# A change to a kernel

A Trainium2 kernel in Tile. Each change is traced through the code before it is run; then its result is given, and at the end why.

## The inputs

From the reference program:

~~~python
D_MODEL = 1024
BATCH = 1
SEQ = 256
DEPTH = 2
N_HEADS = 16
HEAD_DIM = D_MODEL // N_HEADS
ROPE_DIM = HEAD_DIM // 4
ROPE_THETA = 500000.0
ATTN_SCALE = HEAD_DIM ** -0.5
DILATED_PAIRS = ((128, 1), (512, 4), (2048, 16))
N_DIL = len(DILATED_PAIRS)
BAND_BLOCK = 128
MOBA_BLOCK = 256
MOBA_TOPK = 3
MOBA_QCHUNK = 128
D_FF = 2816
CONV_WIDTH = 3
RMS_EPS = 1e-6
N_LAYERS_A = (DEPTH + 1) // 2
N_LAYERS_B = DEPTH // 2
kernel_name = "hybrid_dilated_moba_convffn"
_drawn_inputs = setup_inputs
def setup_inputs(seed: int = 0) -> dict:
    key = jax.random.key(seed)
    ks = jax.random.split(key, 16)
    hd_all = N_HEADS * HEAD_DIM
    def w(k, shape, fan_in):
        return jax.random.normal(k, shape, jnp.float32) * fan_in ** -0.5
    def gain(k, shape):
        return 1.0 + 0.1 * jax.random.normal(k, shape, jnp.float32)
    return {
        'x': jax.random.normal(ks[0], (BATCH, SEQ, D_MODEL), jnp.float32),
        'attn_norm': gain(ks[1], (DEPTH, D_MODEL)),
        'a_w_qkv': w(ks[2], (N_LAYERS_A, D_MODEL, 3 * N_DIL * hd_all), D_MODEL),
        'a_q_norm': gain(ks[3], (N_LAYERS_A, N_DIL, HEAD_DIM)),
        'a_k_norm': gain(ks[4], (N_LAYERS_A, N_DIL, HEAD_DIM)),
        'a_w_o': w(ks[5], (N_LAYERS_A, hd_all, D_MODEL), hd_all),
        'b_w_qkv': w(ks[6], (N_LAYERS_B, D_MODEL, 3 * hd_all), D_MODEL),
        'b_q_norm': gain(ks[7], (N_LAYERS_B, HEAD_DIM)),
        'b_k_norm': gain(ks[8], (N_LAYERS_B, HEAD_DIM)),
        'b_w_o': w(ks[9], (N_LAYERS_B, hd_all, D_MODEL), hd_all),
        'ffn_norm': gain(ks[10], (DEPTH, D_MODEL)),
        'ffn_w_up': w(ks[11], (DEPTH, D_MODEL, 2 * D_FF), D_MODEL),
        'ffn_conv_w': w(ks[12], (DEPTH, CONV_WIDTH, 2 * D_FF), CONV_WIDTH),
        'ffn_conv_b': 0.01 * jax.random.normal(ks[13], (DEPTH, 2 * D_FF), jnp.float32),
        'ffn_w_down': w(ks[14], (DEPTH, D_FF, D_MODEL), D_FF),
    }
def setup_inputs(seed=0):
    import zlib
    import numpy as np
    out = dict(_drawn_inputs(seed))
    spreads = {}
    factors = {'a_q_norm': 2.836,
     'a_k_norm': 2.823,
     'b_q_norm': 3.488,
     'b_k_norm': 3.897,
     'ffn_conv_b': 5.261}
    for name, (base, spread) in spreads.items():
        noise = np.random.default_rng([zlib.crc32(name.encode()), seed]).standard_normal(out[name].shape)
        drawn = base * np.exp(spread * noise) if base else spread * noise
        out[name] = __import__('jax').numpy.asarray(drawn.astype(out[name].dtype))
    for name, factor in factors.items():
        out[name] = (out[name] * factor).astype(out[name].dtype)
    return out
~~~

## The kernel

This version passes the check below. Parts that the changes do not touch are left out, as marked.

~~~python
from contextlib import ExitStack
import numpy as np
import concourse.bass as bass
import concourse.tile as tile
from concourse import mybir
from concourse.masks import make_identity
from concourse._compat import with_exitstack
F32 = mybir.dt.float32
F32R = mybir.dt.float32r
I32 = mybir.dt.int32
AF = mybir.ActivationFunctionType
ALU = mybir.AluOpType
AX = mybir.AxisListType
P = 128
D = 1024
S = 256
NH = 16
HD = 64
NG = 3
DFF = 2816
NFB = DFF // P
PK = 8 + 128 + 128 + 2 * 8 * NFB
EPS = 1e-6
HS = 4
SW = HS * HD
NSEC = NH // HS
NEG = -1.0e30
PAIRS = ((128, 1), (512, 4), (2048, 16))
RAW, WB, QB, TB, AHEAD = 6, 8, 5, 6, 5
WARM, GN = 8, 16
LATE = 12
PUMPS = (0, 0, 0, 1, 1, 1, 1, 1, 1, 1, 1, 1, 1, 0, 1, 1)
PART_TURNS = 80
PART = {"step_C": 0, "step_A": 1, "step_T": 2, "transpose": 3}, {"step_A": 0, "step_C": 1}
PLANS = (14, 24), (14, 20), (16, 24)
LATER = (0, 1), (2, 3)
C_TURN = (34, 30, 33)
V_TURN = {3: (0, 2), 1: (0, 3)}
OUT_UNITS = ((0, 0), (0, 1), (1, 0), (1, 1), (0, 2), (1, 2), (0, 3), (1, 3))
OUT_ORDER = (((1, (0, 0), (0, 1)), (1, (1, 0), (1, 1), (0, 2)), (2, (0, 3)), (0, (1, 2)), (1, (0, 4)), (0, (0, 5)), (0, (0, 6)),
              (0, (0, 7)), (0, (1, 3)), (1, (1, 4)), (1, (1, 5)), (0, (1, 6)), (0, (1, 7))),
             ((1, (0, 0)), (1, (0, 1)), (1, (0, 2)), (1, (0, 3)), (1, (1, 0)), (1, (0, 4)), (1, (0, 5)), (1, (0, 6)), (1, (0, 7)), (1, (1, 1)),
              (1, (1, 2)), (1, (1, 3)), (1, (1, 4)), (1, (1, 5)), (0, (1, 6)), (0, (1, 7))))
def r32(ap):
    return ap.bitcast(F32)
class Stream:
    def __init__(self, nc, pool, srcs):
        self.nc, self.pool, self.srcs = nc, pool, srcs
        self.raw, self.parts = [], []
        self.taken = self.free = self.done = 0
        self.gone = set()
    def load(self, n=RAW):
        while len(self.raw) < min(len(self.srcs), self.done + n):
            src = self.srcs[len(self.raw)]
            t = self.pool.tile(list(src.shape), F32, name="raw", bufs=RAW)
            if len(src.shape) > 3 and src.shape[2] > 1:
                for i in range(src.shape[1]):
                    self.nc.sync.dma_start(t[:, i], src[:, i])
            else:
                self.nc.sync.dma_start(t, src)
            self.raw.append(t)
    def half(self, k):
        i, h = divmod(k, 2)
        raw = self.raw[i]
        if h == 0:
            self.parts.append([self.pool.tile(list(raw.shape), F32R, name=n, bufs=WB) for n in ("whi", "wlo")])
        hi, lo = self.parts[i]
        if i == 0:
            self.nc.scalar.activation(hi[:, h, 0], raw[:, h, 0], AF.Copy)
            self.nc.vector.tensor_copy(hi[:, h, 1], raw[:, h, 1])
        else:
            self.nc.scalar.activation(hi[:, h], raw[:, h], AF.Copy)
        self.nc.vector.tensor_sub(lo[:, h], raw[:, h], r32(hi[:, h]))
        if h == 1:
            self.done += 1
            self.load()
    def start(self, n=1):
        for _ in range(n):
            if len(self.parts) < min(len(self.srcs), self.free + WB):
                raw = self.raw[len(self.parts)]
                hi = self.pool.tile(list(raw.shape), F32R, name="whi", bufs=WB)
                lo = self.pool.tile(list(raw.shape), F32R, name="wlo", bufs=WB)
                self.nc.scalar.activation(hi, raw, AF.Copy)
                self.parts.append((hi, lo))
    def finish(self, n=WB, end=None):
        while self.done < (len(self.parts) if end is None else end) and n > 0:
            n -= 1
            hi, lo = self.parts[self.done]
            self.nc.vector.tensor_sub(lo, self.raw[self.done], r32(hi))
            self.done += 1
            self.load()
    def pump(self, n=1):
        self.start(n)
        self.finish()
    def take(self, n):
        while len(self.parts) < self.taken + n:
            k = len(self.parts)
            self.pump()
            assert len(self.parts) > k
        self.taken += n
        self.finish(self.taken - self.done)
        return [(i, *self.parts[i]) for i in range(self.taken - n, self.taken)]
    def release(self, *units):
        self.gone.update(u[0] for u in units)
        while self.free in self.gone:
            self.free += 1
@with_exitstack
def trunk_kernel(ctx, tc, x, a_w_qkv, a_w_o, b_w_qkv, b_w_o, ffn_norm, ffn_w_up, ffn_w_down, pack, mask_a, mask_b,
                 x_t, out):
    nc = tc.nc
    cp = ctx.enter_context(tc.tile_pool(name="cp", bufs=1))
    wp = ctx.enter_context(tc.tile_pool(name="wp", bufs=1))
    bp = ctx.enter_context(tc.tile_pool(name="bp", bufs=1))
    sp = ctx.enter_context(tc.tile_pool(name="sp", bufs=1))
    ps = ctx.enter_context(tc.tile_pool(name="ps", bufs=1, space=bass.MemoryType.PSUM))
    ctx.enter_context(tc.manual_schedule())
    def qkv_cols(w, k0, nk, c0, n, stride):
        row = w.shape[1]
        return bass.AP(tensor=w.tensor, offset=w.offset + k0 * P * row + c0,
                       ap=[[row, P], [P * row, nk], [stride, n], [1, SW]])
    def qkv_units(w, ng):
        h3 = ng * NH * HD
        for sec in range(NSEC):
            opening = ng == 3 and sec == 0
            if opening:
                yield from (bass.AP(tensor=w.tensor, offset=w.offset + k * P * w.shape[1],
# ... lines 127 to 137 left out
    def out_units(w):
        wv = w.rearrange("(k p) n -> p k n", p=P)
        for n, u in OUT_UNITS:
            yield wv[:, 2 * u:2 * u + 2, n * 512:(n + 1) * 512]
    NPAIR = NFB // 2
    NT = 3
    def downs_after(f, j, e):
        bs = (2 * f - 4, 2 * f - 3)
        if not e or f not in range(2, NPAIR - NT + 2):
            return ()
        return bs[j:j + 1] if f > 2 else bs if j else ()
# ... lines 149 to 161 left out
    ws = Stream(nc, wp, [u for l, (q, ng, o) in enumerate(((a_w_qkv[0], NG, a_w_o[0]), (b_w_qkv[0], 1, b_w_o[0])))
                         for it in (qkv_units(q, ng), out_units(o), ffn_units(l)) for u in it])
    now = [0]
    first, pre, mid, post = {}, {}, {}, {}
    def at(table, dt, fn, *args):
        table.setdefault(now[0] + dt, []).append((fn, args))
    def turn(fn, pump=2, crowded=False):
        t = now[0]
        end = len(ws.parts) if t >= LATE else None
        n = min(pump, 1 if len(ws.parts) - ws.taken >= AHEAD else 2)
        if not crowded:
            ws.start(n)
        for f, a in first.pop(t, ()):
            f(*a)
        ws.finish(1, end)
        for f, a in pre.pop(t, ()):
            f(*a)
        if crowded:
            ws.start(n)
        ws.finish(end=end)
        if fn is not None:
            fn()
        late = post.pop(t, [])
        order = PART[t >= PART_TURNS]
        late.sort(key=lambda fa: order.get(fa[0].__name__, len(order)))
        for f, a in late:
            f(*a)
        now[0] += 1
    xg = cp.tile([P, GN + 2 * D], F32, name="xr")
    gn = xg[:, 0:GN].rearrange("p (l k) -> p l k", l=2)
    xr = xg[:, GN:].rearrange("p (c n) -> p c n", c=2)
    x_T = xg[:, GN:].rearrange("p (k t) -> p k t", t=S)
    def warm_table(func):
        nc.scalar.activation(sp.tile([P, 1], F32, name="wt", bufs=1), ones, func)
    def gain_row(l):
        g = cp.tile([P, D], F32, name="gain", bufs=1)
        nc.gpsimd.dma_start(g, ffn_norm[l:l + 1, :].to_broadcast([P, D]))
        return g
    def load_T(k, nk):
        cols = slice(GN + k * S if k else 0, GN + (k + nk) * S)
        nc.sync.dma_start(xg[:, cols], x_t[:, cols])
    load_T(0, 1)
    plain = bp.tile([P, 512], F32, name="qk", bufs=5)
    nc.vector.memset(plain[:, 0:P], 1.0)
    warm = ps.tile([P, 512], F32, name="S", bufs=4)
    for i in range(WARM):
        nc.tensor.matmul(warm[:, 0:P], plain[:, 0:P], plain[:, 0:P], start=True, stop=True)
    ident = cp.tile([P, P], F32, name="ident")
    make_identity(nc, ident)
    ones = cp.tile([P, 1], F32, name="ones")
    nc.gpsimd.memset(ones, 1.0)
    mhalf = cp.tile([P, 2 * HS], F32, name="mhalf")
# ... lines 214 to 218 left out
    pk = cp.tile([P, PK], F32, name="pk")
    nc.sync.dma_start(pk[:, 0:264], pack[:, 0:264])
    mA = cp.tile([P, 768], F32, name="mA")
    mB = cp.tile([P, 384], F32, name="mB")
# ... lines 223 to 226 left out
    CG = cp.tile([P, 2, 4, 2, 16], F32, name="CG")
    SG = cp.tile([P, 2, 4, 2, 16], F32, name="SG")
    gqk = cp.tile([P, 4], F32, name="gqk")
    def gain_tables(l, eng):
        tab, m0, m1 = ((tabs[0], 0, 6), (tabs[1], 6, 8))[l]
        for c in range(2):
            n = m1 - m0
            g = gbf[:, m0:m1]
            o = CG[:, c].rearrange("p g j d -> p (g j) d")[:, m0:m1]
            eng.tensor_mul(o, tab[:, c, 0:1, :].to_broadcast([P, n, 16]), g)
            o = SG[:, c].rearrange("p g j d -> p (g j) d")[:, m0:m1]
            eng.tensor_mul(o[:, :, 0:8], tab[:, c, 1:2, 0:8].to_broadcast([P, n, 8]), g[:, :, 8:16])
            eng.tensor_mul(o[:, :, 8:16], tab[:, c, 1:2, 8:16].to_broadcast([P, n, 8]), g[:, :, 0:8])
    def key_gains():
        nc.gpsimd.tensor_mul(gqk, gcol[:, 0, :], gcol[:, 1, :])
        nc.gpsimd.tensor_scalar(gqk, gqk, HD ** -0.5, None, op0=ALU.mult)
        nc.gpsimd.memset(gqk[0:16, :], HD ** -0.5)
        nc.gpsimd.memset(gqk[64:80, :], HD ** -0.5)
    def rsqrt_pool(ssq, scale, eps, keep=None, eng=nc.gpsimd):
        n = ssq.shape[-1]
        v = sp.tile([P, 2 * HS], F32, name="rs_v", bufs=2)[:, 0:n]
        eng.tensor_scalar(v, ssq, scale, eps, op0=ALU.mult, op1=ALU.add)
        y = sp.tile([P, 2 * HS], F32, name="rs_y", bufs=4)[:, 0:n] if keep is None else keep
        nc.gpsimd.tensor_tensor(y, v, mhalf[:, 0:n], op=ALU.pow)
        return y
    class Norm:
        def __init__(self, dst, c):
            self.dst, self.c = dst, c
            self.acc = sp.tile([P, 2], F32, name="nacc", bufs=2)
        def square(self, h):
            junk = sp.tile([P, 512], F32, name="sq", bufs=2)
            nc.scalar.activation(junk, xr[:, self.c, h * 512:(h + 1) * 512], AF.Square,
                                 accum_out=self.acc[:, h:h + 1])
        def flip(self, src, name="acc", bufs=3):
            t = ps.tile([P, 512], F32, name=name, bufs=bufs)
            for k in range(4):
                nc.tensor.transpose(t[:, k * P:(k + 1) * P], src[:, k * P:(k + 1) * P], ident)
            return t
    class FullNorm(Norm):
        def __init__(self, dst, c, gain):
            super().__init__(dst, c)
            self.gain = gain
        def scale(self):
            ssq = sp.tile([P, 1], F32, name="rn_s", bufs=4)
            nc.gpsimd.tensor_add(ssq, self.acc[:, 0:1], self.acc[:, 1:2])
            r = rsqrt_pool(ssq, 1.0 / D, EPS, sp.tile([P, 1], F32, name="rn_r", bufs=4))
            self.xn = []
            for h in range(2):
                xn = bp.tile([P, 512], F32, name="qk", bufs=5)
                sl = slice(h * 512, (h + 1) * 512)
                nc.vector.scalar_tensor_tensor(xn, xr[:, self.c, sl], r, self.gain[:, sl], op0=ALU.mult, op1=ALU.mult)
                self.xn.append(xn)
        def transpose(self, h):
            split_T(self.dst, h * 4, 4, self.c, self.flip(self.xn[h]))
    class LateNorm(Norm):
        def __init__(self, dst, c, gain):
            super().__init__(dst, c)
            self.gain = gain
        def scale(self):
            self.ssq = sp.tile([P, 1], F32, name="rn_s", bufs=4)
            nc.gpsimd.tensor_add(self.ssq, self.acc[:, 0:1], self.acc[:, 1:2])
            self.offset()
            self.factor()
        def offset(self):
            self.eps = sp.tile([P, 1], F32, name="rn_e", bufs=4)
            nc.gpsimd.tensor_scalar(self.eps, self.ssq, EPS / D, EPS * EPS, op0=ALU.mult, op1=ALU.add)
        def factor(self):
            self.r = rsqrt_pool(self.ssq, 1.0 / D, EPS, sp.tile([P, 1], F32, name="rn_r", bufs=4))
        def transpose(self, h):
            xg = bp.tile([P, 512], F32, name="qk", bufs=5)
            t = self.flip(xr[:, self.c, h * 512:(h + 1) * 512], "S", 4)
            g = self.gain[:, h * 4:h * 4 + 4, None].to_broadcast([P, 4, P])
            nc.vector.tensor_mul(xg.rearrange("p (k t) -> p k t", t=P), t.rearrange("p (k t) -> p k t", t=P), g)
            split_T(self.dst, h * 4, 4, self.c, xg)
    class FirstNorm:
        def __init__(self, dst, gain):
            self.dst, self.gain, self.sq = dst, gain, []
            self.ssq, self.e = (sp.tile([P, 2], F32, name=n, bufs=1) for n in ("rn_s2", "rn_e2"))
        def split(self, k):
            hi, lo, g = self.dst[:, k, 0], self.dst[:, k, 1], self.gain[:, k:k + 1]
            nc.scalar.activation(hi, x_T[:, k], AF.Copy, scale=g)
            nc.vector.scalar_tensor_tensor(lo, x_T[:, k], g, r32(hi), op0=ALU.mult, op1=ALU.subtract)
        def square(self, k):
            sq = bp.tile([P, 2, S], F32, name="qk", bufs=5)
            nc.scalar.activation(sq, x_T[:, k:k + 2], AF.Square)
            self.sq.append(sq)
            if k % 4:
                a, b = self.sq[-2:]
                nc.vector.tensor_add(a, a, b)
                if k == 6:
                    nc.vector.tensor_add(self.sq[0], self.sq[0], a)
        def fold(self):
            nc.vector.tensor_add(self.sq[0][:, 0], self.sq[0][:, 0], self.sq[0][:, 1])
        def sums(self):
            acc = ps.tile([P, 512], F32, name="S", bufs=4)
            for c in range(2):
                nc.tensor.matmul(acc[:, c:c + 1], self.sq[0][:, 0, c * P:(c + 1) * P], ones, start=True, stop=True)
            nc.scalar.activation(self.ssq, acc[:, 0:2], AF.Copy)
            nc.gpsimd.tensor_scalar(self.e, self.ssq, EPS / D, EPS * EPS, op0=ALU.mult, op1=ALU.add)
        def factors(self):
            self.rt = rsqrt_pool(self.ssq, 1.0 / D, EPS, sp.tile([P, 2], F32, name="rn_r2", bufs=1))
        def of(self, c):
            return FirstChunk(self, c)
    class FirstChunk:
        def __init__(self, both, c):
            self.both, self.c = both, c
            self.eps = both.e[:, c:c + 1]
        @property
        def r(self):
            return self.both.rt[:, self.c:self.c + 1]
    def split_T(dst, k0, nk, c, src_ps, spread=False):
        if spread:
            d = dst[:, k0:k0 + nk].rearrange("p k j (i a c) -> p j c k a i", a=2, c=2)[:, :, c]
            hi, lo = d[:, 0], d[:, 1]
            s = src_ps[:, 0:nk * P].rearrange("p (k a i) -> p k a i", a=2, i=64)
        else:
            cs = slice(c * P, (c + 1) * P)
            hi, lo = dst[:, k0:k0 + nk, 0, cs], dst[:, k0:k0 + nk, 1, cs]
            s = src_ps[:, 0:nk * P].rearrange("p (k t) -> p k t", t=P)
        nc.scalar.activation(hi, s, AF.Copy)
        nc.vector.tensor_sub(lo, s, r32(hi))
    def new_T():
        return cp.tile([P, 8, 2, S], F32R, name="xT", bufs=2)
    def new_acc():
        return ps.tile([P, 512], F32, name="acc", bufs=3)
    def mm3(acc, T, k, c, hi, lo, first, last):
        cs = slice(c * P, (c + 1) * P)
        nc.tensor.matmul(acc, T[:, k, 0, cs], hi, start=first, stop=False)
        nc.tensor.matmul(acc, T[:, k, 1, cs], hi, start=False, stop=False)
        nc.tensor.matmul(acc, T[:, k, 0, cs], lo, start=False, stop=last)
    def attention(xT, norms, ng, g0, mask):
        dil = ng == 3
        moff = 3 * P if dil else P
        aT = new_T()
        def product(done, bank=None):
            box = {}
            def part(c, u):
                def go():
                    if c == 0:
                        box[u] = ws.take(2)
                    if u == 0:
                        box["acc", c] = new_acc() if bank is None or c else ps.tile([P, 512], F32, name=bank, bufs=4)
                    for i, (_, hi, lo) in enumerate(box[u]):
                        if i == 1:
                            for f, a in mid.pop(now[0], ()):
                                f(*a)
                        for kk in range(2):
# ... lines 374 to 381 left out
            for c in range(2):
                for u in (0, 2):
                    yield part(c, u)
        def opening(dones):
            accs = []
            def part(k):
                def go():
                    if k == 0:
                        accs.extend([new_acc(), new_acc()] if g == 0 else
                                    [new_acc(), ps.tile([P, 512], F32, name="O", bufs=1)] for g in range(2))
                    unit, = ws.take(1)
                    for g in range(2):
                        if g == 1:
                            for f, a in mid.pop(now[0], ()):
                                f(*a)
                        hi, lo = (w[:, g].rearrange("p j n -> p (j n)") for w in unit[1:])
                        for i, w in ((0, hi), (1, hi), (0, lo)):
                            for c in range(2):
                                nc.tensor.matmul(accs[g][c], xT[:, k, i, c * P:(c + 1) * P], w,
                                                 start=(k == 0 and i == 0 and w is hi), stop=(k == 7 and w is lo))
                    ws.release(unit)
                    if k == 7:
# ... lines 404 to 407 left out
            for k in range(8):
                yield part(k)
        def qk_block(sec, g, res, rq):
            res.append(None)
            def done(c, acc, late=None):
                qk = bp.tile([P, 512], F32, name="qk", bufs=5)
                if late is None:
                    squares(acc, c, qk)
                nc.scalar.activation(qk, acc, AF.Copy)
                if late is not None:
                    at(post, late, squares, qk, c, qk)
            def squares(src, c, qk):
                sq = sp.tile([P, 512], F32, name="sq", bufs=2)
                nc.scalar.activation(sq, src, AF.Square)
                at(first, 1, head_sums, c, qk, sq)
            def head_sums(c, qk, sq):
                ssq = sp.tile([P, 8], F32, name="qssq", bufs=2)
                nc.vector.tensor_reduce(ssq, sq.rearrange("p (h d) -> p h d", d=HD), axis=AX.X, op=ALU.add)
                t4 = qk.rearrange("p (j h d) -> p j h d", j=2, d=HD)
                ra = sp.tile([P, 2, HS, 16], F32, name="ra", bufs=1)
                rb = sp.tile([P, 2, HS, 16], F32, name="rb", bufs=1)
                cg = CG[:, c, g0 + g]
                sg = SG[:, c, g0 + g]
                nc.vector.tensor_mul(ra, t4[:, :, :, 0:16], cg[:, :, None, :].to_broadcast([P, 2, HS, 16]))
                rs = rsqrt_pool(ssq, 1.0 / HD, norms[c].eps, eng=nc.vector)
                for lo_, hi_ in ((0, 8), (8, 0)):
                    nc.vector.tensor_mul(rb[:, :, :, lo_:lo_ + 8], t4[:, :, :, hi_:hi_ + 8],
                                         sg[:, :, None, lo_:lo_ + 8].to_broadcast([P, 2, HS, 8]))
                nc.vector.tensor_add(t4[:, :, :, 0:16], ra, rb)
                at(first, 1, factors, c, qk, rs)
            def factors(c, qk, rs):
                h0 = 0 if dil else HS
                if not dil:
                    rq[c] = rs
                t3 = qk.rearrange("p (h d) -> p h d", d=HD)[:, h0:]
                nc.vector.tensor_mul(t3, t3, rs[:, h0:, None].to_broadcast([P, 8 - h0, HD]))
                at(post, 2 if dil and sec == 0 else 1, transpose, c, qk)
            def transpose(c, qk):
                if c == 0:
                    if dil and g > 0:
                        res[g] = [bp.tile([P, 2, 2, P], F32R, name="t0", bufs=TB) for _ in range(2)]
                    elif dil:
                        res[g] = [bp.tile([P, 2, 2, S], F32R, name="kT", bufs=QB) for _ in range(2)]
                    else:
                        res[g] = (bp.tile([P, 2, 2, P], F32R, name="t0", bufs=TB),
                                  bp.tile([P, 2, 2, P], F32R, name="t0", bufs=TB),
                                  bp.tile([P, 2, 2, S], F32R, name="kT", bufs=QB))
                tp = ps.tile([P, 512], F32, name="S", bufs=4) if dil and sec == 0 and g < 2 else new_acc()
                for i in range(4):
                    nc.tensor.transpose(tp[:, i * P:(i + 1) * P], qk[:, i * P:(i + 1) * P], ident)
                q = tp[:, 0:2 * P].rearrange("p (r t) -> p r t", r=2)
                k = tp[:, 2 * P:4 * P].rearrange("p (r t) -> p r t", r=2)
                gk = gqk[:, g0 + g:g0 + g + 1]
                cs = slice(c * P, (c + 1) * P)
                copies, subs = [], []
                def plain(t0):
                    copies.extend(((r32(t0[:, 0]), q, 1.0), (r32(t0[:, 1]), k, gk)))
                def split(hi, lo, src, scale):
                    copies.append((hi, src, 1.0 if scale is None else scale))
                    subs.append((hi, lo, src, scale))
                if dil and g > 0:
                    plain(res[g][c])
                elif dil:
                    qT, kT = res[g]
                    split(kT[:, :, 0, cs], kT[:, :, 1, cs], k, gk)
                    split(qT[:, 0, :, cs], qT[:, 1, :, cs], q, None)
                else:
                    t0, q1, kT = res[g]
                    split(kT[:, :, 0, cs], kT[:, :, 1, cs], k, gk)
                    if c == 0:
                        plain(t0)
                    else:
                        split(q1[:, 0], q1[:, 1], q, None)
                for o, src, scale in copies:
                    nc.scalar.activation(o, src, AF.Copy, scale=scale)
                at(first, 1, second_parts, subs)
            def second_parts(subs):
                for hi, lo, src, scale in subs:
                    if scale is None:
                        nc.vector.tensor_sub(lo, src, r32(hi))
                    else:
                        nc.vector.scalar_tensor_tensor(lo, src, scale, r32(hi), op0=ALU.mult, op1=ALU.subtract)
            return done
        def new_v():
            return bp.tile([P, 2, SW], F32, name="v2", bufs=4)
        def v_first(res):
            def done(c, acc):
                rt = norms[c].r
                t = res[c][1] if res[c] else new_v()
                res[c] = [bp.tile([P, SW], F32, name="v1", bufs=4), t]
                nc.scalar.activation(res[c][0], acc[:, 0:SW], AF.Copy, scale=rt)
                for a in range(2):
                    r = slice(a * 64, (a + 1) * 64)
                    nc.scalar.activation(t[r, a], acc[r, SW:2 * SW], AF.Copy, scale=rt[r])
            yield from product(done)
        def v_last(both):
            def done(c, acc):
                rt = norms[c].r
                if not dil:
                    t = new_v()
                    nc.scalar.activation(t, acc.rearrange("p (s n) -> p s n", s=2), AF.Copy, scale=rt)
                for i, res in enumerate(both):
                    if not dil:
                        res[c] = [t[:, i]]
                        continue
                    if not res[c]:
                        res[c] = [None, new_v()]
                    t = res[c][1]
                    for a in range(2):
                        r = slice(a * 64, (a + 1) * 64)
                        nc.scalar.activation(t[64 - a * 64:128 - a * 64, a], acc[r, i * SW:(i + 1) * SW], AF.Copy,
                                             scale=rt[r])
            yield from product(done)
        O, weights, starts = {}, {}, []
        def step_A(sec, c, heads, qkT, v, rq):
            n = 3 * P if dil else (c + 1) * P
            cs = slice(c * P, (c + 1) * P)
            banks = [ps.tile([P, 512], F32, name="S", bufs=4) for _ in range(len(heads) if dil else 2)]
            place = [(banks[i], 0) if dil else (banks[i % 2], i // 2 * n) for i in range(len(heads))]
            todo = [(s2, o, slice(h % 2 * HD, h % 2 * HD + HD), h // 2) for (s2, o), h in zip(place, heads)]
            pairs = [todo[i:i + 2] for i in range(0, len(heads), 2)]
            for two in pairs:
                if not dil and c == 0:
                    t0 = qkT[0][0]
                    for s2, o, rows, pr in two:
                        nc.tensor.matmul(s2[:, o:o + n], r32(t0[rows, 0, pr]), r32(t0[rows, 1, pr]),
                                         start=True, stop=True)
                    continue
                q, kT = (qkT[0][0][:, :, :, cs], qkT[0][1]) if dil else qkT[0][1:]
# ... lines 537 to 540 left out
            for two in pairs if dil else ():
                for a in range(2):
                    r = slice(a * 64, (a + 1) * 64)
                    for j in range(2):
                        t = qkT[1 + (a + j) % 2][c]
                        for s2, o, rows, pr in two:
                            oj = o + S + j * 64
                            nc.tensor.matmul(s2[r, oj:oj + 64], r32(t[rows, 0, pr, r]), r32(t[rows, 1, pr, r]),
                                             start=True, stop=True)
            if dil:
                sm, st = [], []
                for i in (0, 2):
                    at(pre if i and sec < NSEC - 1 else first, 1, step_E, c, heads, rq, place, n, slice(i, i + 2), sm, st)
                at(first, 2, step_R, heads, sm, st, n)
                at(post, 2 if sec == NSEC - 1 else 4, step_T, sec, c, heads, v, sm, n)
                return
            for d, i, k in ((1, 0, 2), (3, 2, 2)) if c else ((0, 0, 4),):
                sm, st = [], []
                at(first, d + 1, step_E, c, heads[i:i + k], rq, place[i:i + k], n, slice(0, k), sm, st)
                at(first, d + 2, step_R, heads[i:i + k], sm, st, n)
                at(post, d + (3 if sec == NSEC - 1 else 2), step_T, sec, c, heads[i:i + k], v, sm, n)
        def step_E(c, heads, rq, place, n, part, sm, st):
            if not st:
                st.extend(sp.tile([P, 4], F32, name=t, bufs=2) for t in ("den", "mx", "nbias"))
            den, mx, nb_ = st
            t = bp.tile([P, 768], F32, name="sm", bufs=2)
            these = range(len(heads))[part]
            sm.extend(t[:, i * n:(i + 1) * n] for i in range(len(these)))
            for i in these:
                s2, o = place[i]
                nc.vector.tensor_tensor_reduce(
                    out=sm[i], in0=s2[:, o:o + n], in1=mask[:, c * moff:c * moff + n],
                    op0=ALU.add, op1=ALU.max, scale=1.0, scalar=-3.0e38, accum_out=mx[:, i:i + 1])
            if dil:
                nc.vector.tensor_scalar_mul(nb_[:, part], mx[:, part], -1.0)
            else:
                f = rq[c][:, heads[these[0]]:heads[these[-1]] + 1]
                nc.vector.scalar_tensor_tensor(nb_[:, part], mx[:, part], -1.0, f, op0=ALU.mult, op1=ALU.mult)
            for i in these:
                nc.scalar.activation(sm[i], sm[i], AF.Exp, bias=nb_[:, i:i + 1],
                                     scale=1.0 if dil else rq[c][:, heads[i]:heads[i] + 1], accum_out=den[:, i:i + 1])
        def step_R(heads, sm, st, n):
            den = st[0]
            rd = sp.tile([P, 4], F32, name="rd", bufs=2)
            nc.vector.reciprocal(rd[:, 0:len(heads)], den[:, 0:len(heads)])
            for i in range(len(heads)):
                nc.vector.tensor_scalar(sm[i], sm[i], rd[:, i:i + 1], None, op0=ALU.mult)
        def step_T(sec, c, heads, v, sm, n):
            tot = n * len(heads)
            Tp = [ps.tile([P, 512], F32, name="S", bufs=4) for _ in range((tot + 511) // 512)]
            for b in range(tot // P):
                o = b % 4 * P
                i = b * P % n
                nc.tensor.transpose(Tp[b // 4][:, o:o + P], sm[b * P // n][:, i:i + P], ident)
            at(pre, 1, step_V, sec, c, heads, v, Tp, tot)
        def step_V(sec, c, heads, v, Tp, tot):
            pT = [bp.tile([P, 768], F32, name="pT", bufs=4) for _ in range((tot + 767) // 768)]
            cuts = sorted({*range(0, tot, 512), *range(0, tot, 768)}) + [tot]
            for o, e in zip(cuts, cuts[1:]):
                nc.scalar.activation(pT[o // 768][:, o % 768:o % 768 + e - o], Tp[o // 512][:, o % 512:o % 512 + e - o], AF.Copy)
            whole = sec < NSEC - 1
            key = sec if whole else (sec, c)
            held = weights.pop(key, []) + [(c, heads, pT, v)]
            if heads[-1] < HS - 1 and (whole or not dil) or whole and c == 0:
                weights[key] = held
            else:
                at(post, starts[sec] + C_TURN[sec] - now[0] if whole and dil else 1, step_C, sec, held)
        def step_C(sec, held):
            for c, heads, pT, v in held:
                if heads[0] == 0:
                    both = c and O.get((sec, 0)) is not None and held[0][0] == 0
                    O[sec, c] = O[sec, 0] if both else ps.tile([P, 2, S], F32, name="O", bufs=1)
                nblk = 3 if dil else c + 1
                for i in range(0, len(heads), 2):
                    blocks = [(b, slice(0, P), v[b][0]) for b in range(2 if dil else nblk)]
                    if dil:
                        blocks[1:1] = [(2, slice(a * 64, a * 64 + 64), v[c][1][:, a]) for a in range(2)]
                    for n, (b, q, vb) in enumerate(blocks):
                        for j, h in enumerate(heads[i:i + 2]):
                            o, p = h // 2 * P, ((i + j) * nblk + b) * P % 768
                            t = pT[((i + j) * nblk + b) * P // 768]
                            nc.tensor.matmul(O[sec, c][j * HD:(j + 1) * HD, c, o + q.start:o + q.stop],
                                             vb[:, h * HD:(h + 1) * HD], t[:, p + q.start:p + q.stop],
                                             start=(n == 0), stop=(n == len(blocks) - 1))
                if heads[-1] == HS - 1:
                    at(first, 1, split_T, aT, sec * 2, 2, c, O[sec, c][:, c], dil)
        if dil:
            plan, odd, begin = ([(s, c, (0, 1, 2, 3)) for c, s in enumerate(p)] for p in PLANS)
            last = [(13, 0, (0, 1, 2, 3)), (16, 1, (0, 1, 2, 3))]
        else:
            plan, odd, begin, last = ([(s, c, (0, 1, 2, 3)) for c in range(2)] for s in (7, 7, 8, 7))
        pumps = PUMPS if dil else (2, 0, 0, 2, 1, 2)
        vs = [[None, None] for _ in range(NSEC)]
        for sec in range(NSEC):
            qk, v, rq = [], vs[sec], {}
            starts.append(now[0])
            for s, c, heads in last if sec == NSEC - 1 else begin if sec == 0 else odd if sec % 2 else plan:
                at(post, s, step_A, sec, c, heads, qk, v, rq)
            dones = [qk_block(sec, g, qk, rq) for g in range(ng)]
            if dil and sec == 0:
                gens = [opening(dones), product(dones[2], "S")]
            else:
                gens = [product(d) for d in dones]
            gens += [v_first(v)] if dil else []
            gens += [v_last(vs[sec // 2 * 2:sec // 2 * 2 + 2])] if sec in V_TURN[ng] else []
            fns = [fn for gen in gens for fn in gen]
            if sec == 0:
                fns[0:5] = [fns[i] for i in (range(5) if dil else (0, 1, 4, 2, 3))]
            for i, fn in enumerate(fns):
                turn(fn, pumps[i] if sec == 0 and i < len(pumps) else 2, dil and sec == NSEC - 1 and i > 12)
        return aT
    def out_proj(l, aT, dst):
        gain = gain_row(l)
        acc, units = {}, {}
        norms = [FullNorm(dst, c, gain) for c in range(2)]
        def piece(*idx):
            def go():
                for c, i in idx:
# ... lines 659 to 662 left out
                    if u == 0:
                        acc[c, n] = ps.tile([P, 512], F32, name="S" if c and n else "acc", bufs=4 if c and n else 3)
                    for kk in range(2):
                        k = 2 * u + kk
                        mm3(acc[c, n], aT, k, c, hi[:, kk], lo[:, kk], k == 0, k == 7)
                    if c == 1:
                        ws.release(units[n, u])
                    if u == 3:
# ... lines 671 to 673 left out
                        if n == 1:
                            norms[c].scale()
                            if c == 0:
                                at(post, 3, norms[c].transpose, 0)
                                at(post, 3, norms[c].transpose, 1)
            return go
        for pump, *idx in OUT_ORDER[l]:
            turn(piece(*idx), pump, l == 0)
        at(mid, 1, norms[1].transpose, 0)
        at(post, 1, norms[1].transpose, 1)
    def ffn(xT, l, end):
        cw = cwT[l]
        dacc = []
        acts, dw = {}, {}
        st0 = [{"acc": ps.tile([P, 512], F32, name="S", bufs=4)} for _ in range(2)]
        box = {}
        def first_up(c, i):
            def go():
# ... lines 692 to 695 left out
                for k in range(4 * i, 4 * i + 4):
                    if k % 4 == 2:
                        for f, a in mid.pop(now[0], ()):
                            f(*a)
                    _, hi, lo = box[i][k // 2 % 2]
# ... lines 701 to 704 left out
                if i == 1:
                    u = bp.tile([P, 512], F32, name="qk", bufs=5)
                    nc.scalar.activation(u, box["acc"], AF.Copy)
                    at(post, 1, flip, c, u)
            return go
        def flip(c, u):
            for j in range(2):
                for e in range(2):
                    o = e * S + c * P
                    nc.tensor.transpose(st0[j]["acc"][:, o:o + P], u[:, j * S + e * P:j * S + e * P + P], ident)
            if c == 1:
                for j in range(2):
                    st0[j]["t"] = bp.tile([P, 512], F32, name="qk", bufs=5)
                    at(pre, 1 + 2 * j, conv, 0, j, st0[j])
        banks = [0]
        def up(f, j, e, st):
            def go():
                unit, = ws.take(1)
                if e == 0:
                    st["t"] = bp.tile([P, 512], F32, name="qk", bufs=5)
                    st["acc"] = bp.tile([P, 768], F32, name="sm", bufs=2)[:, 0:512]
                banks[0] += 1
                acc = ps.tile([P, 512], F32, name="O", bufs=1) if banks[0] % 4 == 2 else new_acc()
                _, hi, lo = unit
                for k in range(8):
                    nc.tensor.matmul(acc, hi[:, k], xT[:, k].rearrange("p j t -> p (j t)"),
                                     start=(k == 0), stop=False)
                for k in range(8):
                    nc.tensor.matmul(acc[:, S:2 * S], lo[:, k], xT[:, k, 0], start=False, stop=(k == 7))
                ws.release(unit)
                at(first, 1, join, e, acc, st)
                if e == 1:
                    at(first if f == NPAIR - 1 and j else pre, 1, conv, f, j, st)
            return go
        def join(e, acc, st):
            small = bp.tile([P, 768], F32, name="pT", bufs=4)[:, 0:S]
            nc.scalar.activation(small, acc[:, S:2 * S], AF.Copy)
            nc.vector.tensor_add(st["acc"][:, e * S:(e + 1) * S], acc[:, 0:S], small)
        def conv(f, j, st):
            t = st["t"]
            us = [st["acc"][:, e * S:(e + 1) * S] for e in range(2)]
            ts = [t[:, e * S:(e + 1) * S] for e in range(2)]
            bs = [j * NFB + 2 * f + e for e in range(2)]
# ... lines 748 to 753 left out
            if j == 0:
                at(first, 1, nc.scalar.activation, t, t, AF.Silu)
                acts[f] = t
            else:
                g = acts[f]
                nc.vector.tensor_mul(g, g, t)
                acts[f] = bp.tile([P, 2, 512], F32R, name="kT", bufs=QB)
                at(first, 1, parts_of, acts[f], g)
        def parts_of(ah, g):
            nc.scalar.activation(ah[:, 0], g, AF.Copy)
            at(first, 1, nc.vector.tensor_sub, ah[:, 1], g, r32(ah[:, 0]))
        PAUSE = (1, 1, 1, NFB - 3)
        def down(b, c, ns=(0, 1), piece=None):
            f, e = divmod(b, 2)
            cs = slice(e * S + c * P, e * S + (c + 1) * P)
            if not dacc:
                dacc.extend([ps.tile([P, 512], F32, name="S", bufs=4) for _ in range(2)] for _ in range(2))
# ... lines 771 to 780 left out
        def downs(b):
            def go():
                for c in range(2):
                    down(b, c)
            return go
# ... lines 786 to 796 left out
        def tail(c, bs, ns):
            def go():
                for b in bs:
                    down(b, c, ns)
                if bs[-1] == NFB - 1:
                    for n in ns:
                        end(c, n, dacc[c][n])
            return go
        def rest_of(n):
            sl = slice(n * 512, (n + 1) * 512)
            nc.vector.tensor_add(xr[:, 1, sl], dacc[1][n], xr[:, 1, sl])
        def last(bs, n):
            def go():
                for c0, o in ((n * 512, ps.tile([P, 512], F32, name="O", bufs=1)), (n * 512 + S, new_acc())):
                    for b in bs:
                        down(b, 1, (), (o[:, 0:S], slice(c0, c0 + S), b == bs[0], b == bs[-1]))
                    end(1, n, o[:, 0:S], c0)
                ws.release(*(dw[b] for b in bs))
            return go
# ... lines 816 to 826 left out
    def ready(n):
        for h in range(2):
            n.transpose(h)
    nc.scalar.activation(sp.tile([P, 512], F32, name="sq", bufs=2)[:, 0:P], ident, AF.Copy)
# ... lines 831 to 846 left out
    aT = attention(xT, norms, NG, 0, mA)
# ... lines 848 to 853 left out
    def end0(c, n, acc):
        sl = xr[:, c, n * 512:(n + 1) * 512]
        nc.vector.tensor_add(sl, acc, sl)
        norms2[c].square(n)
        if n == 1:
            norms2[c].scale()
            if c == 0:
                at(post, 1, ready, norms2[0])
# ... lines 862 to 864 left out
    aT = attention(xT2, norms2, 1, 3, mB)
    xT = new_T()
    out_proj(1, aT, xT)
    def end1(c, n, acc, c0=None):
        c0 = n * 512 if c0 is None else c0
        sl = slice(c0, c0 + acc.shape[-1])
        nc.vector.tensor_add(xr[:, c, sl], acc, xr[:, c, sl])
        nc.sync.dma_start(out[0, c * P:(c + 1) * P, sl], xr[:, c, sl])
    ffn(xT, 1, end1)
_INS = ["x", "a_w_qkv", "a_w_o", "b_w_qkv", "b_w_o", "ffn_norm", "ffn_w_up", "ffn_w_down"]
def _transposed(x, norm):
    return np.concatenate([_gains(norm), x[0][_classes()].reshape(S, 8, P).transpose(2, 1, 0).reshape(P, 8 * S)], 1)
def _gains(norm):
    return norm.reshape(-1, P).T
def _rope():
    f = np.float32
    inv = f(500000.0) ** (-np.arange(0, 16, 2, dtype=f) / f(16))
    ang = np.arange(S, dtype=f)[:, None] * inv.astype(f)[None, :]
    cos, sin = np.cos(ang).astype(f), np.sin(ang).astype(f)
    return np.stack([np.concatenate([cos, cos], 1), np.concatenate([-sin, sin], 1)], 1)
def _pack(a_q_norm, a_k_norm, b_q_norm, b_k_norm, ffn_conv_w, ffn_conv_b):
    g = np.stack([np.concatenate([a_q_norm[0], b_q_norm]), np.concatenate([a_k_norm[0], b_k_norm])])
    col = np.tile(g.transpose(2, 0, 1).reshape(HD, 8), (2, 1))
    rope = _rope().reshape(S, 32)
    tab = [r.reshape(2, P, 32).transpose(1, 0, 2).reshape(P, 64) for r in (rope[_classes()], rope)]
    rows = np.broadcast_to(g[:, :, 0:16].transpose(1, 0, 2).reshape(1, 128), (P, 128))
    taps = np.concatenate([ffn_conv_w, ffn_conv_b[:, None]], 1).reshape(2, 4 * 2 * NFB, P)
    return np.concatenate([col, *tab, rows, taps[0].T, taps[1].T], 1)
def _classes():
    return np.concatenate([np.arange(r, S, 4) for r in (0, 2, 1, 3)])
def _constants():
# ... lines 896 to 902 left out
    for c in range(2):
        q = o[c * P:(c + 1) * P]
        mask_a.append(ms[0][q][:, o])
        A, B = q[:64], q[64:]
# ... lines 907 to 911 left out
def kernel(**inputs):
# ... lines 913 to 915 left out
    arrays, args = {}, []
# ... lines 917 to 919 left out
    for name in _INS + list(more):
        a = np.ascontiguousarray(more[name] if name in more else inputs[name])
        arrays[f"in_{name}_dram"] = a
        args.append(nc.dram_tensor(f"in_{name}_dram", a.shape, mybir.dt.from_np(a.dtype), kind="ExternalInput").ap())
    args.append(nc.dram_tensor("out_0_dram", (1, S, D), F32, kind="ExternalOutput").ap())
# ... lines 925 to 929 left out
~~~

## The check

Each version is built for the chip and then run in the instruction-level simulator with its race detector on. The run must end, and the outputs must be finite and agree with the reference within bounds. A version can fail by a data race, a semaphore race, a deadlock, NaN or inf, wrong values, a read of memory that it has not written, or a refusal by the build. The simulator fills memory that was never written with NaN and refuses most reads of bytes that still belong to an earlier tile. Tile gives a tile its slot at its first write; tiles of one tag take their slots in the order in which the code first writes them, while other ready work may be reordered; a deadlock over slots is found when the kernel is built.

## Change 1, to the kernel above

~~~diff
--- before.py
+++ after.py
@@ -39,8 +39,8 @@
 OUT_UNITS = ((0, 0), (0, 1), (1, 0), (1, 1), (0, 2), (1, 2), (0, 3), (1, 3))
 OUT_ORDER = (((1, (0, 0), (0, 1)), (1, (1, 0), (1, 1), (0, 2)), (2, (0, 3)), (0, (1, 2)), (1, (0, 4)), (0, (0, 5)), (0, (0, 6)),
               (0, (0, 7)), (0, (1, 3)), (1, (1, 4)), (1, (1, 5)), (0, (1, 6)), (0, (1, 7))),
-             ((1, (0, 0)), (1, (0, 1)), (1, (0, 2)), (1, (0, 3)), (1, (1, 0)), (1, (0, 4)), (1, (0, 5)), (1, (0, 6)), (1, (0, 7)), (1, (1, 1)),
-              (1, (1, 2)), (1, (1, 3)), (1, (1, 4)), (1, (1, 5)), (0, (1, 6)), (0, (1, 7))))
+             ((1, (0, 0)), (1, (0, 1)), (1, (0, 2)), (1, (0, 3)), (1, (1, 0)), (1, (0, 4)), (1, (0, 5)), (1, (1, 1)), (1, (1, 2)), (1, (1, 3)),
+              (1, (0, 6)), (1, (0, 7)), (1, (1, 4)), (1, (1, 5)), (0, (1, 6)), (0, (1, 7))))
 def r32(ap):
     return ap.bitcast(F32)
 class Stream:
@@ -182,8 +182,8 @@
         if fn is not None:
             fn()
         late = post.pop(t, [])
-        order = PART[t >= PART_TURNS]
-        late.sort(key=lambda fa: order.get(fa[0].__name__, len(order)))
+        part = PART[t >= PART_TURNS]
+        late.sort(key=lambda fa: part.get(fa[0].__name__, len(part)))
         for f, a in late:
             f(*a)
         now[0] += 1
@@ -334,7 +334,7 @@
         @property
         def r(self):
             return self.both.rt[:, self.c:self.c + 1]
-    def split_T(dst, k0, nk, c, src_ps, spread=False):
+    def split_T(dst, k0, nk, c, src_ps, spread=False, parts="hl"):
         if spread:
             d = dst[:, k0:k0 + nk].rearrange("p k j (i a c) -> p j c k a i", a=2, c=2)[:, :, c]
             hi, lo = d[:, 0], d[:, 1]
@@ -343,8 +343,10 @@
             cs = slice(c * P, (c + 1) * P)
             hi, lo = dst[:, k0:k0 + nk, 0, cs], dst[:, k0:k0 + nk, 1, cs]
             s = src_ps[:, 0:nk * P].rearrange("p (k t) -> p k t", t=P)
-        nc.scalar.activation(hi, s, AF.Copy)
-        nc.vector.tensor_sub(lo, s, r32(hi))
+        if "h" in parts:
+            nc.scalar.activation(hi, s, AF.Copy)
+        if "l" in parts:
+            nc.vector.tensor_sub(lo, s, r32(hi))
     def new_T():
         return cp.tile([P, 8, 2, S], F32R, name="xT", bufs=2)
     def new_acc():
@@ -554,11 +556,13 @@
                 at(first, 2, step_R, heads, sm, st, n)
                 at(post, 2 if sec == NSEC - 1 else 4, step_T, sec, c, heads, v, sm, n)
                 return
-            for d, i, k in ((1, 0, 2), (3, 2, 2)) if c else ((0, 0, 4),):
-                sm, st = [], []
-                at(first, d + 1, step_E, c, heads[i:i + k], rq, place[i:i + k], n, slice(0, k), sm, st)
-                at(first, d + 2, step_R, heads[i:i + k], sm, st, n)
-                at(post, d + (3 if sec == NSEC - 1 else 2), step_T, sec, c, heads[i:i + k], v, sm, n)
+            end = sec == NSEC - 1
+            steps = [(d, slice(i, i + k), [], []) for d, i, k in (((0, 0, 2), (1 if end else 2, 2, 2)) if c else ((0, 0, 4),))]
+            for d, hs, sm, st in steps:
+                at(first, d + 1, step_E, c, heads[hs], rq, place[hs], n, slice(0, len(heads[hs])), sm, st)
+            for d, hs, sm, st in steps:
+                at(first, d + 2, step_R, heads[hs], sm, st, n)
+                at(post, d + (3 if end else 2), step_T, sec, c, heads[hs], v, sm, n)
         def step_E(c, heads, rq, place, n, part, sm, st):
             if not st:
                 st.extend(sp.tile([P, 4], F32, name=t, bufs=2) for t in ("den", "mx", "nbias"))
@@ -592,19 +596,20 @@
                 o = b % 4 * P
                 i = b * P % n
                 nc.tensor.transpose(Tp[b // 4][:, o:o + P], sm[b * P // n][:, i:i + P], ident)
-            at(pre, 1, step_V, sec, c, heads, v, Tp, tot)
-        def step_V(sec, c, heads, v, Tp, tot):
+            early = not dil and sec < 2 and c and heads[-1] == HS - 1
+            at(first if early else pre, 1, step_V, sec, c, heads, v, Tp, tot, early)
+        def step_V(sec, c, heads, v, Tp, tot, early):
             pT = [bp.tile([P, 768], F32, name="pT", bufs=4) for _ in range((tot + 767) // 768)]
             cuts = sorted({*range(0, tot, 512), *range(0, tot, 768)}) + [tot]
             for o, e in zip(cuts, cuts[1:]):
                 nc.scalar.activation(pT[o // 768][:, o % 768:o % 768 + e - o], Tp[o // 512][:, o % 512:o % 512 + e - o], AF.Copy)
-            whole = sec < NSEC - 1
+            whole = sec < NSEC - 1 or not dil
             key = sec if whole else (sec, c)
             held = weights.pop(key, []) + [(c, heads, pT, v)]
-            if heads[-1] < HS - 1 and (whole or not dil) or whole and c == 0:
+            if heads[-1] < HS - 1 and whole or whole and c == 0:
                 weights[key] = held
             else:
-                at(post, starts[sec] + C_TURN[sec] - now[0] if whole and dil else 1, step_C, sec, held)
+                at(post, starts[sec] + C_TURN[sec] - now[0] if whole and dil else 0 if early else 1, step_C, sec, held)
         def step_C(sec, held):
             for c, heads, pT, v in held:
                 if heads[0] == 0:
@@ -623,18 +628,23 @@
                                              vb[:, h * HD:(h + 1) * HD], t[:, p + q.start:p + q.stop],
                                              start=(n == 0), stop=(n == len(blocks) - 1))
                 if heads[-1] == HS - 1:
-                    at(first, 1, split_T, aT, sec * 2, 2, c, O[sec, c][:, c], dil)
+                    if dil:
+                        at(first, 1, split_T, aT, sec * 2, 2, c, O[sec, c][:, c], True)
+                    else:
+                        args = aT, sec * 2, 2, c, O[sec, c][:, c], False
+                        first.setdefault(now[0] + 1, []).insert(c, (split_T, (*args, "h")))
+                        at(first, 1, split_T, *args, "l")
         if dil:
             plan, odd, begin = ([(s, c, (0, 1, 2, 3)) for c, s in enumerate(p)] for p in PLANS)
             last = [(13, 0, (0, 1, 2, 3)), (16, 1, (0, 1, 2, 3))]
         else:
-            plan, odd, begin, last = ([(s, c, (0, 1, 2, 3)) for c in range(2)] for s in (7, 7, 8, 7))
+            plan, odd, last = ([(s, 0, (0, 1, 2, 3)), (s + d, 1, (0, 1, 2, 3))] for s, d in ((6, 2), (5, 2), (7, 3)))
         pumps = PUMPS if dil else (2, 0, 0, 2, 1, 2)
         vs = [[None, None] for _ in range(NSEC)]
         for sec in range(NSEC):
             qk, v, rq = [], vs[sec], {}
             starts.append(now[0])
-            for s, c, heads in last if sec == NSEC - 1 else begin if sec == 0 else odd if sec % 2 else plan:
+            for s, c, heads in last if sec == NSEC - 1 else begin if dil and sec == 0 else odd if sec % 2 else plan:
                 at(post, s, step_A, sec, c, heads, qk, v, rq)
             dones = [qk_block(sec, g, qk, rq) for g in range(ng)]
             if dil and sec == 0:
~~~

### Trace

1. The diff, hunk by hunk.
 - `OUT_ORDER[1]`: pieces (1,1), (1,2), (1,3) now come before (0,6), (0,7). Touches PSUM tags "acc" (3) and "S" (4), and stream units.
 - `turn`: a rename, `order` to `part`.
 - `split_T`: a `parts` argument guards the ACT copy and the DVE subtraction.
 - `step_A`, non-dilated tail: for c = 1 the second pair's offset d falls from 3 to 2 (1 in the last section). Both step_E are registered before the step_R. Tags "sm" (2), "den"/"mx"/"nbias"/"rd" (2).
 - `step_T`/`step_V`: an `early` flag moves step_V to `first` and step_C to offset 0.
 - `whole` is now true for every non-dilated section, so weights are held across both c.
 - `step_C` tail: hi and lo become two entries, hi inserted at index c.
 - plans: `(6,8)`, `(5,7)`, `(7,10)` replace 7/8; `begin` is left undefined when not dil.

2. Names. `begin if dil and sec == 0` reads `begin` only when dil, where it is unpacked. `end` in step_A is a local bool; nothing else in attention uses `end`. `part` in `turn` is local. `split_T(..., True)` puts True in `spread` and keeps parts "hl". `(*args, "h")` supplies seven positions: dst, k0, nk, c, src, spread, parts. All match.

3. Reordered output pieces. Units follow OUT_UNITS: indices 0..7 = (0,0),(0,1),(1,0),(1,1),(0,2),(1,2),(0,3),(1,3). Group n=0 ends at index 6, n=1 at 7. New order: c0 indices 0-3, then (1,0), (0,4), (0,5), (1,1), (1,2), (1,3), (0,6), (0,7), (1,4)... A c=1 piece i needs its unit taken by c=0 first: c0 0-5 precede (1,1)-(1,3). Closed. Each accumulator keeps its order u = 0..3. Accumulators: acc[0,0], acc[0,1], acc[1,0] are "acc" (3 slots); acc[1,1] is "S". Previously (1,0) already came before (0,4), so acc[1,0] was opened at the same place; (1,2) opens acc[1,1], an "S" slot, while c0 n=1 is unfinished.
 Does that block an "acc" request? With three acc slots held, any `new_acc` in between would have to wait on (0,6)/(0,7). FullNorm.transpose of c=0 is the next "acc" tile, at post +3 after (0,7): now after (1,4),(1,5),(1,6). It needs one slot, and acc[0,0] and acc[0,1] are drained by then. Norm scaling uses "qk" tiles. (0,7) is at index 11, so +3 is turn index 14; the last turn is 15. c=1 finishes at 15 and its transposes come later through mid/post. Order kept.

4. Stream slots in that order. Release happens at c=1. Up to (0,5) six units are taken with one released, then (1,1)-(1,3) release three more before (0,6). Fewer units are held than before, where seven were held at (0,7). WB = 8. Closed, with more room.

5. Turn indices of a non-dilated section. `gens`: product(dones[0]) gives 4 turns; `v_last` adds 4 when sec is in `V_TURN[1]` = (0,3). So sections have 8, 4, 4, 8 turns: starts 0, 8, 12, 16, end 24. In sections 0 and 3, v_last fills `vs[sec//2*2 : +2]`: section 0 fills vs[0],vs[1]; section 3 fills vs[2],vs[3].
 Section 0 order is (0,1,4,2,3): turns 0,1 = QK c0; turn 2 = V c0 u0; turns 3,4 = QK c1; turns 5,6,7 = V c0 u2, c1 u0, c1 u2. With `box[u]` taken at c == 0: fine.

6. Are q/k ready for step_A? QK done at the end of c0 is turn 1, c1 turn 4. Done at T (late unseen, partly left out): squares at T, head_sums first T+1, factors first T+2, transpose post T+3, second_parts first T+4. c0: transpose post 4, parts 5. c1: transpose post 7, parts 8 (if `late` is None). step_A c0 at post 7, needs t0 of c0 and, since c == 0, no splits: written at 4. step_A c1 at post 10: needs q1 and kT, written by first 8. Closed.
 Section 1: start 8, QK c0 ends turn 9, c1 ends turn 11. transpose c0 post 12, c1 post 14, parts first 15. step_A at 8+5 = 13 and 8+7 = 15 (post). The parts at first 15 precede post 15. Closed.
 Section 2: start 12, c1 ends turn 15; transpose post 18, parts first 19. step_A at 18 and 20. c0 at 18 reads t0, written by the transpose of c0 at post 16. Closed.
 Section 3: start 16. QK turns 16-19; c1 transpose post 22, parts first 23. `last`=(7,10): step_A at post 23 and 26. Closed. Should a `late` of one turn apply, section 1's c1 parts would be first 16, after post 15; the old plan's 8+7 = 15 for c1 had the same c1 turn in section 1, and in section 2 old 19, section 3 old 23, section 0 old 8 with parts at 8. So c1 is not earlier anywhere; c0 is earlier by one or two, with t0 at least one turn ready.

7. rq. step_E reads `rq[c]`, set in factors at T+2, before the transpose. Closed.

8. V readiness. Section 2's v comes from section 3's v_last: turns 20-23, c0 done at 21, c1 at 23. Section 2: c0 step_A at 18, d=0: step_E first 19, step_R first 20, step_T post 20, step_V pre 21, held. c1 step_A 20: d=0 E 21, R 22, T post 22, V pre 23 held; d=2: E 23, R 24, T post 24; `early` = sec<2 false; V pre 25; step_C post 26. v c1 written at 23 by `done`. Closed.
 Section 0: c1 step_A 10: pair 1 E 11, R 12, T post 12, V pre 13 held; pair 2 E 13, R 14, T post 14, early V first 15, C post 15. v finished at turn 7. Section 1: c1 at 15: pair 1 E 16, R 17, T 17, V 18; pair 2 E 18, R 19, T 19, V first 20, C post 20; v from turn 7. Closed.
 Section 3: c0 at 23: E 24, R 25, d+3 so T 26, V 27. c1 at 26: d = 0 and 1: E 27, 28; R 28, 29; T 29, 30; V 30, 31; C 32. v from 23. Attention ends at turn 24, and the rest run in out_proj's sixteen turns, 24-39.

9. Does aT reach the projection in time? Unit u covers k = 2u, 2u+1, and a section writes k0 = sec*2. So unit u needs section u, for the chosen c. Section 3: step_C post 32, split first 33. OUT_ORDER[1] turns 24+: (0,0)=24, (0,1)=25, (0,2)=26, (0,3)=27, (1,0)=28, (0,4)=29, (0,5)=30, (1,1)=31, (1,2)=32, (1,3)=33, (0,6)=34, (0,7)=35. u by index: 0:0, 1:1, 2:0, 3:1, 4:2, 5:2, 6:3, 7:3. (0,6) at 34 is after split 33. Section 2's split is first 27: (0,4) at 29. Section 1: C post 20, split 21. All c0 and c1 splits come together; c1 index 4 is at 36. Closed; this is the reason for the new order.

10. `first` insertion order. For held entries c0, c1pair1, c1pair2, split registers when heads[-1]==3: c0 then c1pair2. Turn t's list: c0 h inserted at 0, c0 l appended; c1 h inserted at 1, c1 l appended. Result: h0, h1, (older), l0, l1. hi is before lo for each c. If other entries X pre-exist: h0, h1, X, l0, l1. Correct.

11. PSUM bank O. `both = c and O.get((sec,0)) is not None and held[0][0]==0`: held[0] is c0, so c1 pair 1 (heads[0]==0) shares the bank; for pair 2, heads[0]=2, so O[sec,c] remains. One O tile of [P,2,256] is 2 KiB, one bank. Matmuls: start=True at (j rows, c, o); the group closes before another starts in the same rows and columns. first_mm clears bits bank-wide in that quadrant pair but closed groups keep data; the two j groups interleave but lie on rows 0-63 and 64-127, different quadrants, as the Trainium skill's PSUM page requires. Already c0 groups are finished before c1. Closed.
 O is bufs=1: here the next O tile follows the split's reads in code order: C at post 15, splits first 16; next C at post 20, 26, 32. The ffn's O comes later. Product banks inside ng==1 use `bank=None`. Closed.

12. Tag "sm" (2 slots of 768). c0: 4 heads × 128 = 512, one tile. c1 pairs: 2×256 each, one tile. Sections: S0 c0 E first 8, T post 9; c1 E 11→T 12, E 13→T 14. S1 c0 step_A 13: E first 14, R 15, T 15. Live at 14: S0 pair 2 (13-14) and S1 c0: two. S1 pair 1 E 16-T 17, pair 2 E 18-T 19. S2 c0 E 19, T 20: two. S2 pair 1 E 21-T 22; pair 2 E 23-T 24. S3 c0 E 24-T 26; pair 1 E 27-T 29, pair 2 E 28-T 30. At first 24, S2 pair 2 and S3 c0: two; S3 c0 frees at post 26 before E 27. Never three. The small tiles "den", "mx", "nbias", "rd" follow the same intervals; den's last read is R.

13. Tag "S" (4 banks). step_A takes 2, held until both step_E; step_T takes 1 until step_V. S0: c0 A 7→E 8; T 9→V 10; c1 A post 10 (2 banks) → E 11, E 13; T post 12 (1) → V 13. Order at 13: both E are first, V pre, then S1 c0 A post 13 (2). T 14 → V first 15: S1 c0's banks are read at E 14. S1 T 15 → V pre 16; S1 c1 A post 15 (2): live T plus 2 = 3. T 17→V 18; S2 c0 A post 18: S1 c1 banks end at E first 18. T 19; S2 T 20 and S2 c1 A 20: 1+2. T 22→23; S3 c0 A 23 after E 23. T 24→25; S3 c0 T 26 and c1 A 26: 3. E 27, 28; T 29→30, T 30→31. acc[1,1] "S" opens at (1,2), turn 32. The transposes of FullNorm use "acc". No count exceeds four; every evacuation is issued before the request.

14. Tag "pT" (4 slots) with longer holding. S0: V 10, 13, first 15 hold three until C post 15; S1: V pre 16, 18, 20, C 20: the first may take the fourth slot and the rest wait only on C 15. S2: V 21, 23, 25, C 26. S3: 27, 30, 31, C 32. At most three live. Closed. "v2" (4): section 0 makes two, section 3 two; the next readers are done. t0/kT are unchanged in count: t0 6 slots at two per section, kT 5 at one.
 t0 of S0 (two), S1 at 12, S2 at 16, S3 at 20: S3's reuse slots of S0, read at A post 10. Closed.

15. Does `early` C at post 15 run within the same turn? V is in `first` and calls `at(post, 0, ...)`, before `post.pop(t)` of that turn. Closed. For V in `pre` the offset is 1. If `first` held T... no, T is post.
 Order at first 15: second_parts for S1 c1, S1 step_R, and V coexist; they are independent.

16. Weighing. The riskiest new access is the split hi/lo read of aT and O, closed by the insert at index c ahead of both appended lo parts, and by split 33 preceding (0,6) at 34. The left-out lines of product could shift `late`, but c1's step_A is nowhere earlier than before. No fault was found; the forecast is a pass.

Verdict before the run: it passes the check (chance of passing: 87 in 100).

### Result

The version passed the check. It also gave the right result on a Trainium2 chip.

## Why change 1 passed

A near version read memory that it had not written, or went out of bounds:

~~~text
RuntimeError: Attempt to read data for sbuf tensor xT_5076 (id: 886) accessed memory that's potentially conflicting with
  - xT_2933 (line 352, id: 528)
~~~

From that version to this one:

~~~diff
--- before.py
+++ after.py
@@ -335,5 +335,5 @@
         def r(self):
             return self.both.rt[:, self.c:self.c + 1]
-    def split_T(dst, k0, nk, c, src_ps, spread=False, later=None):
+    def split_T(dst, k0, nk, c, src_ps, spread=False, parts="hl"):
         if spread:
             d = dst[:, k0:k0 + nk].rearrange("p k j (i a c) -> p j c k a i", a=2, c=2)[:, :, c]
@@ -344,9 +344,8 @@
             hi, lo = dst[:, k0:k0 + nk, 0, cs], dst[:, k0:k0 + nk, 1, cs]
             s = src_ps[:, 0:nk * P].rearrange("p (k t) -> p k t", t=P)
-        nc.scalar.activation(hi, s, AF.Copy)
-        if later is None:
+        if "h" in parts:
+            nc.scalar.activation(hi, s, AF.Copy)
+        if "l" in parts:
             nc.vector.tensor_sub(lo, s, r32(hi))
-        else:
-            at(first, later, nc.vector.tensor_sub, lo, s, r32(hi))
     def new_T():
         return cp.tile([P, 8, 2, S], F32R, name="xT", bufs=2)
@@ -633,5 +632,7 @@
                         at(first, 1, split_T, aT, sec * 2, 2, c, O[sec, c][:, c], True)
                     else:
-                        first.setdefault(now[0] + 1, []).insert(c, (split_T, (aT, sec * 2, 2, c, O[sec, c][:, c], False, 0)))
+                        args = aT, sec * 2, 2, c, O[sec, c][:, c], False
+                        first.setdefault(now[0] + 1, []).insert(c, (split_T, (*args, "h")))
+                        at(first, 1, split_T, *args, "l")
         if dil:
             plan, odd, begin = ([(s, c, (0, 1, 2, 3)) for c, s in enumerate(p)] for p in PLANS)
~~~

Version 1 holds where non-dilated `step_C` hands `aT` to the projection. It runs from `post` and registers both parts for the coming turn: `first.setdefault(now[0] + 1, []).insert(c, (split_T, (*args, "h")))` and `at(first, 1, split_T, *args, "l")`. That list is not yet popped, so the hi copy and the lo subtraction are both issued, hi first for each c.

The near version called `split_T` with `later=0`. `split_T` itself runs inside `for f, a in first.pop(t, ()):`, so `at(first, later, nc.vector.tensor_sub, ...)` put the subtraction into a fresh `first[t]`. The list for t was already popped and `now[0]` only rises, so it was never issued and the lo half of `aT` was never written. `mm3` reads that half as `T[:, k, 1, cs]`. With `name="xT", bufs=2` those bytes still belonged to an older tile, which fits the message "xT_5076 ... conflicting with - xT_2933". The message gives tiles, not halves, but the lo subtraction is the only operation that the two versions issue differently, so the lo half is the part left unwritten. The deciding rule comes from the code: an entry added at offset 0 runs only in a table popped later in that turn.

The trace in hindsight. Steps 9 and 10 decided it: lo parts registered a turn ahead, section 3's split at 33 before (0,6) at 34. False: step 6, "step_A c0 at post 7" and "step_A c1 at post 10": section 0 takes `plan`, so 6 and 8. This carries into step 8 ("step_A 10"; C is post 13, not 15), 11 ("C at post 15, splits first 16"; 13 and 14), 12 ("E first 8"; 7, and "Live at 14 ... two" is one, since section 0's pair 2 runs 11 to 12), 13 ("c0 A 7"; 6), 14 ("V 10, 13, first 15"; 9, 11, 13, and "read at A post 10"; 8) and 15 ("Order at first 15"; V runs at 13). Step 6's "earlier by one or two" misses section 3, unchanged at 23. Slot maxima recount the same: sm two, S three, pT three. Step 6's `late` and step 3's "drained by then" rest on left-out lines; the pass settles both for the simulator.

To carry over. When a change defers work through per-turn lists, check for each deferred call whether the list it joins is still to be popped in that turn; an entry added to a list already popped for the same turn is silently lost.
